# A change to a kernel

A Trainium2 kernel in Tile. Each change is traced through the code before it is run; then its result is given, and at the end why.

## The inputs

From the reference program:

~~~python
D_MODEL = 1024
BATCH = 1
SEQ = 256
DEPTH = 1
ATTN_HEADS = 8
ATTN_HEAD_DIM = 64
ATTN_WIDTH = ATTN_HEADS * ATTN_HEAD_DIM
MOBA_BLOCK = 256
MOBA_TOPK = 3
MOBA_Q_BLOCK = 64
REL_BUCKETS = 32
REL_MAX_DISTANCE = 128
DN_HEADS = 4
DN_HEAD_K = 128
DN_HEAD_V = 128
DN_QK_WIDTH = DN_HEADS * DN_HEAD_K
DN_V_WIDTH = DN_HEADS * DN_HEAD_V
DN_CONV_WIDTH = 4
DN_CONV_CH = 2 * DN_QK_WIDTH + DN_V_WIDTH
DN_CHUNK = 64
D_MIX = ATTN_WIDTH + DN_V_WIDTH
IN_COLS = 4 * ATTN_WIDTH + DN_CONV_CH + DN_V_WIDTH + 2 * DN_HEADS
EPS = 1e-6
kernel_name = "hymba_moba_gated_deltanet_layer"
_drawn_inputs = setup_inputs
def setup_inputs(seed: int = 0) -> dict:
    key = jax.random.key(seed)
    ks = jax.random.split(key, 12)
    f32 = jnp.float32
    x = jax.random.normal(ks[0], (BATCH, SEQ, D_MODEL), f32)
    rel_bias = 0.5 * jax.random.normal(ks[1], (REL_BUCKETS, ATTN_HEADS), f32)
    norm_w = 1.0 + 0.02 * jax.random.normal(ks[2], (DEPTH, D_MODEL), f32)
    w_in = jax.random.normal(ks[3], (DEPTH, D_MODEL, IN_COLS), f32) * D_MODEL ** -0.5
    q_norm_w = 1.0 + 0.02 * jax.random.normal(ks[4], (DEPTH, ATTN_HEAD_DIM), f32)
    k_norm_w = 1.0 + 0.02 * jax.random.normal(ks[5], (DEPTH, ATTN_HEAD_DIM), f32)
    conv_w = jax.random.normal(ks[6], (DEPTH, DN_CONV_WIDTH, DN_CONV_CH), f32) * DN_CONV_WIDTH ** -0.5
    a_log = jnp.log(jax.random.uniform(ks[7], (DEPTH, DN_HEADS), f32, minval=1.0, maxval=16.0))
    dt = jnp.exp(jax.random.uniform(ks[8], (DEPTH, DN_HEADS), f32,
                                    minval=math.log(1e-3), maxval=math.log(1e-1)))
    dt_bias = dt + jnp.log(-jnp.expm1(-dt))
    dn_norm_w = 1.0 + 0.02 * jax.random.normal(ks[9], (DEPTH, DN_HEAD_V), f32)
    w_out = jax.random.normal(ks[10], (DEPTH, D_MIX, D_MODEL), f32) * D_MIX ** -0.5
    return {"x": x, "rel_bias": rel_bias, "norm_w": norm_w, "w_in": w_in,
            "q_norm_w": q_norm_w, "k_norm_w": k_norm_w, "conv_w": conv_w,
            "a_log": a_log, "dt_bias": dt_bias, "dn_norm_w": dn_norm_w, "w_out": w_out}
def setup_inputs(seed=0):
    import zlib
    import numpy as np
    out = dict(_drawn_inputs(seed))
    spreads = {}
    factors = {'norm_w': 4.033, 'q_norm_w': 8.0, 'k_norm_w': 8.0, 'dn_norm_w': 19.623, 'rel_bias': 5.633}
    for name, (base, spread) in spreads.items():
        noise = np.random.default_rng([zlib.crc32(name.encode()), seed]).standard_normal(out[name].shape)
        drawn = base * np.exp(spread * noise) if base else spread * noise
        out[name] = __import__('jax').numpy.asarray(drawn.astype(out[name].dtype))
    for name, factor in factors.items():
        out[name] = (out[name] * factor).astype(out[name].dtype)
    return out
~~~

## The kernel

This version passes the check below.

~~~python
import math
from contextlib import ExitStack
import concourse.bass as bass
import concourse.tile as tile
from concourse import mybir
from concourse._compat import with_exitstack
F32 = mybir.dt.float32
F32R = mybir.dt.float32r
AF = mybir.ActivationFunctionType
ALU = mybir.AluOpType
AX = mybir.AxisListType
P = 128
S = 256
D = 1024
KT = 8
AH = 8
AD = 64
DH = 4
DK = 128
EPS = 1e-6
NEG = -1e30
ZC = 520
C_ID, C_MN, C_U, C_ND = range(4)
P_NW, P_CW, P_DNW, P_QW, P_KW, P_AL, P_DT, P_HF = 0, 8, 56, 57, 58, 59, 63, 67
P_COLS = 68
CSK, SQA, PY, PN, CVB, PW, W_NORM2, NS, NWARM = 7, (0, 1, 2, 3), (), (), 5, (), 3, 5, 7
LD, LS, PRI = 7, 4, 100
OUTS = ((0, 2), (0, 0), (1, 2), (1, 0), (0, 3), (1, 3), (0, 1), (1, 1))
WAITS = {
    ("attention", 0): 1, ("attention", 1): 1, ("attention", 2): 4, ("attention", 3): 1, ("attention", 4): 6,
    ("attention", 5): 1, ("attention", 6): 1, ("attention", 7): 1, ("attention", 8): 4, ("base0", 0): 1,
    ("base0", 1): 47, ("base0", 2): 2, ("base0", 3): 2, ("base0", 4): 6, ("base0", 5): 4, ("base0", 6): 1,
    ("base0", 7): 2, ("base0", 8): 1, ("base1", 0): 1, ("base1", 1): 29, ("base1", 2): 1, ("base1", 3): 3,
    ("base1", 4): 1, ("base1", 5): 1, ("base1", 6): 9, ("base1", 7): 2, ("base1", 8): 1, ("bias", 0): 5,
    ("bias", 1): 1, ("gates", 0): 1, ("gates", 1): 17, ("gates", 2): 2, ("gates", 3): 1, ("head0", 0): 4,
    ("head0", 1): 2, ("head0", 2): 1, ("head1", 0): 1, ("head1", 1): 3, ("head1", 2): 18, ("head2", 0): 1,
    ("head2", 1): 3, ("head2", 2): 1, ("head3", 0): 1, ("head3", 1): 4, ("head3", 2): 2, ("head4", 0): 1,
    ("head4", 1): 14, ("head4", 2): 6, ("head5", 0): 1, ("head5", 1): 24, ("head5", 2): 2, ("head6", 0): 1,
    ("head6", 1): 24, ("head6", 2): 3, ("head7", 0): 1, ("head7", 1): 23, ("head7", 2): 7, ("heads00", 0): 4,
    ("heads00", 1): 5, ("heads01", 0): 7, ("heads01", 1): 1, ("heads10", 0): 1, ("heads10", 1): 8,
    ("heads11", 0): 1, ("heads11", 1): 7, ("norm", 0): 1, ("norm", 1): 4, ("norm", 2): 3, ("prep0", 0): 1,
    ("prep0", 1): 5, ("prep0", 2): 3, ("prep0", 3): 1, ("prep0", 4): 1, ("prep0", 5): 1, ("prep0", 6): 1,
    ("prep0", 7): 1, ("prep0", 8): 9, ("prep2", 0): 1, ("prep2", 1): 1, ("prep2", 2): 13, ("prep2", 3): 2,
    ("prep2", 4): 1, ("prep2", 5): 1, ("prep2", 6): 1, ("prep2", 7): 1, ("prep2", 8): 10, ("scan0", 0): 1,
    ("scan0", 1): 12, ("scan0", 2): 1, ("scan0", 3): 13, ("scan0", 4): 9, ("scan0", 5): 21, ("scan1", 0): 1,
    ("scan1", 1): 3, ("scan1", 2): 1, ("scan1", 3): 3, ("scan1", 4): 1, ("scan1", 5): 3, ("scan2", 0): 12,
    ("scan2", 1): 1, ("scan2", 2): 1, ("scan2", 3): 2, ("scan2", 4): 2, ("scan2", 5): 5, ("scan3", 0): 1,
    ("scan3", 1): 22, ("scan3", 2): 6, ("scan3", 3): 14, ("scan3", 4): 1, ("scan3", 5): 5,
}
SEGS = (2, 0, 1, 3)
W_NORM, W_BA, W_PREP, W_BASE, W_LV, W_SC, W_Y, W_QK, W_SM, W_PT, W_HD, NH = 7, 16, 4, 34, 2, 3, 5, 6, 2, 2, 3, 4
@with_exitstack
def tile_hymba_layer(ctx: ExitStack, tc: tile.TileContext, xt, wz, wdn, wat, wout, rb, cst, oneh, out):
    nc = tc.nc
    PE, ACT, DVE, POOL = nc.tensor, nc.scalar, nc.vector, nc.gpsimd
    ctx.enter_context(tc.manual_schedule(engines={mybir.EngineType.PE}))
    cp = ctx.enter_context(tc.tile_pool(name="cp", bufs=1))
    wp = ctx.enter_context(tc.tile_pool(name="wp", bufs=4))
    rp = ctx.enter_context(tc.tile_pool(name="rp", bufs=2))
    pp = ctx.enter_context(tc.tile_pool(name="pp", bufs=1, space=bass.MemoryType.PSUM))
    dr = ctx.enter_context(tc.tile_pool(name="dr", bufs=1, space=bass.MemoryType.DRAM))
    def new(shape, name, dt=F32):
        return cp.tile(shape, dt, name=name, tag=name)
    def rot(shape, name, tag, bufs=2, dt=F32):
        return rp.tile(shape, dt, name=name, tag=tag, bufs=bufs)
    psum = [pp.tile([P, 512], F32, name=f"ps{i}", tag=f"ps{i}") for i in range(8)]
    free = list(psum)
    done = {"scan": 0, "att": 0, "T": 0, "vz": 0}
    streams = []
    keep = [2]
    def grab():
        while len(free) <= keep[0]:
            yield
        return free.pop(0)
    def start(name, gen, wait=1):
        streams.append([gen, WAITS.get((name, 0), wait), name, 0])
    def advance():
        for s in list(streams):
            s[1] -= 1
            if s[1] <= 0:
                try:
                    with tc.high_priority(PRI):
                        w = next(s[0])
                    if w is None:
                        s[1] = 1
                    else:
                        s[3] += 1
                        s[1] = WAITS.get((s[2], s[3]), w)
                except StopIteration:
                    streams.remove(s)
    nosync = mybir.DependencyInfo(mybir.DependencyClass.NoSync, mybir.DependencyReason.DATA)
    def after(a, b):
        tc.add_manual_dep(a.ins, b.ins.name, nosync, reason="activation table order")
        return a
    table = [ACT.preload_act_table_set("natural_log_exp_and_others"), 0, 0]
    group = []
    def act(*a, **k):
        i = after(ACT.activation(*a, **k), table[0])
        group.append(i)
        return i
    def new_table(name):
        i = ACT.preload_act_table_set(name)
        for j in group:
            after(i, j)
        group.clear()
        table[0] = i
    def rsqrt(y, m):
        POOL.tensor_tensor(out=y, in0=m, in1=mhalf.to_broadcast(list(m.shape)), op=ALU.pow)
    ones = new([P, P], "ones")
    DVE.memset(ones, 1.0)
    mhalf = new([P, 1], "mhalf")
    POOL.memset(mhalf, -0.5)
    for _ in range(NWARM):
        PE.matmul(psum[7][:, :P], lhsT=ones, rhs=ones, start=True, stop=True)
    px = new([P, P_COLS + KT * S], "px")
    pr = px[:, 0:P_COLS]
    x = px[:, P_COLS:].rearrange("p (k s) -> p k s", k=KT)
    cs = new([P, 3, P], "cs")
    cs2 = pr[:, P_HF:P_HF + 1]
    ident = cs[:, C_ID, :]
    U = cs[:, C_U, :]
    WB = 1024
    chunks = ([(f"z{i}", wz[i], ZC) for i in range(KT)]
              + [(f"d{i}", wdn[i], 1024) for i in range(12)]
              + [(f"a{s}{i}", wat[4 * s + i], 1024) for hf in range(2) for s in SEGS for i in (2 * hf, 2 * hf + 1)]
              + [(f"o{mh}{n}", wout[4 * mh + n], 1024) for mh, n in OUTS])
    raws, halves = [], []
    def parts(i, n):
        return [slice(0, n)] if i else [slice(0, S), slice(S, n)]
    def load():
        if len(raws) < len(chunks):
            name, src, n = chunks[len(raws)]
            t = wp.tile([P, WB], F32, name=f"wr_{name}", tag="wr", bufs=4)
            for r in parts(len(raws), n):
                nc.sync.dma_start(t[:, r], src[:, r])
            raws.append(t)
    def split():
        if len(halves) < len(chunks):
            name, _, n = chunks[len(halves)]
            raw = raws[len(halves)]
            h = wp.tile([P, WB], F32R, name=f"wh_{name}", tag="wh", bufs=4)
            l = wp.tile([P, WB], F32R, name=f"wl_{name}", tag="wl", bufs=4)
            eng = POOL if len(halves) in PW else DVE
            for r in parts(len(halves), n):
                ACT.copy(h[:, r], raw[:, r])
                eng.tensor_tensor(out=l[:, r], in0=raw[:, r], in1=h[:, r].bitcast(F32), op=ALU.subtract)
            halves.append((h, l))
    def chunk(i):
        while len(raws) < min(i + LD, len(chunks)):
            load()
        while len(halves) < min(i + LS, len(chunks)):
            split()
        return halves[i]
    for k in range(KT):
        r = slice(P_COLS + k * S if k else 0, P_COLS + (k + 1) * S)
        nc.sync.dma_start(px[:, r], xt[:, r])
        load()
        if k == CSK:
            nc.sync.dma_start(cs, cst[:, 0:3, :])
    xh = new([P, KT, S], "xh", F32R)
    xl = new([P, KT, S], "xl", F32R)
    yh = new([P, 8, S], "yh", F32R)
    yl = new([P, 8, S], "yl", F32R)
    rtok = new([P, 2], "rtok")
    rhalf = new([P, 2], "rhalf")
    emt = new([P, 2], "emt")
    rbc = new([P, S], "rbc")
    zd = new([P, 2, 512], "zd")
    bt = new([P, 4, 2], "bt")
    G = new([P, 8], "G")
    eG = new([P, 8], "eG")
    neG = new([P, 8], "neG")
    eD = new([P, 8], "eD")
    E = rot([P, 8, P], "E", "E", 1)
    kq = [new([P, 2, S], f"kq{h}") for h in range(DH)]
    vc = [rot([P, S], f"vc{h}", "vc", 4) for h in range(DH)]
    LT = new([P, 8, P], "LT")
    aT = new([P, 8, P], "aT")
    ktok = new([P, DH, P], "ktok")
    vt = new([P, DH, 2, P], "vt")
    eq = new([P, DH, 2], "eq")
    cv = new([P, DH, 2], "cv")
    cvd = new([P, DH, 2], "cvd")
    M = new([64, 8, 64], "M")
    MT = new([P, 8, P], "MT")
    Mts = [new([P, 4, 32], f"Mt{g}") for g in range(2)]
    for t in (M, MT):
        POOL.memset(t, 0.0)
    for t in Mts:
        nc.gpsimd.dma_start(t, cst[:, C_ND, :])
    qT = new([P, 4, S], "qT")
    kT = new([P, 4, S], "kT")
    V = new([P, 2, 512], "V")
    T = new([P, AH, S], "T")
    qkw = new([P, 1], "qkw")
    def gemm(ps, xs, w, k, c, cols, first, last):
        xa, xb = (t[:, k, c * P:(c + 1) * P] for t in xs)
        wh, wl = w
        PE.matmul(ps, lhsT=xa, rhs=wh[:, cols], start=first, stop=False)
        PE.matmul(ps, lhsT=xb, rhs=wh[:, cols], start=False, stop=False)
        PE.matmul(ps, lhsT=xa, rhs=wl[:, cols], start=False, stop=last)
    def two(t):
        return t.rearrange("p (c d) -> p c d", c=2)
    def xsplit(k):
        w = pr[:, P_NW + k:P_NW + k + 1]
        ACT.activation(xh[:, k, :], x[:, k, :], AF.Copy, scale=w)
        DVE.scalar_tensor_tensor(out=xl[:, k, :], in0=x[:, k, :], scalar=w, in1=xh[:, k, :].bitcast(F32),
                                 op0=ALU.mult, op1=ALU.subtract)
    def norm():
        ps = yield from grab1()
        for i in range(4):
            sq = rot([P, 2, S], f"sq{i}", "k2", 4)
            xi = x[:, 2 * i:2 * i + 2, :]
            if i in SQA:
                ACT.activation(sq, xi, AF.Square)
            else:
                POOL.tensor_tensor(out=sq, in0=xi, in1=xi, op=ALU.mult)
            sqs.append(sq)
        for i, j in ((0, 1), (2, 3), (0, 2)):
            DVE.tensor_tensor(out=sqs[i], in0=sqs[i], in1=sqs[j], op=ALU.add)
        sq = sqs[0]
        DVE.tensor_tensor(out=sq[:, 0, :], in0=sq[:, 0, :], in1=sq[:, 1, :], op=ALU.add)
        yield W_NORM
        for c in range(2):
            PE.matmul(ps[:, c:c + 1], lhsT=sqs[0][:, 0, c * P:(c + 1) * P], rhs=ones[:, 0:1], start=True, stop=True)
        m = new([P, 2], "mtok")
        DVE.tensor_scalar(out=m, in0=ps[:, 0:2], scalar1=1.0 / D, scalar2=EPS, op0=ALU.mult, op1=ALU.add)
        rsqrt(rtok, m)
        done["rtok"] = 1
        DVE.tensor_scalar(out=rhalf, in0=rtok, scalar1=0.5, scalar2=None, op0=ALU.mult)
        DVE.tensor_scalar(out=emt, in0=m, scalar1=EPS, scalar2=None, op0=ALU.mult)
        yield W_NORM2
        for c in range(2):
            PE.matmul(ps[:, S + c * P:S + (c + 1) * P], lhsT=rtok[:, c:c + 1].to_broadcast([P, P]), rhs=ident, start=True,
                      stop=True)
        ACT.copy(rbc, ps[:, S:])
        free.append(ps)
        table[2] = 1
        convs()
    sqs = []
    def gates(zb):
        while "rtok" not in done:
            yield
        ba = new([P, 2, 8], "ba")
        for c in range(2):
            ACT.activation(ba[:, c, :], zb[2][:, c * S:c * S + 8], AF.Copy, scale=rtok[:, c:c + 1])
        for c in range(2):
            ACT.activation(zd[:, c, 0:248], zb[2][:, c * S + 8:(c + 1) * S], AF.Copy, scale=rtok[:, c:c + 1])
            ACT.activation(zd[:, c, 248:512], zb[c][:, 0:264], AF.Copy, scale=rtok[:, c:c + 1])
        free.extend(zb)
        beta = new([P, 2, 4], "beta")
        act(beta, ba[:, :, 0:4], AF.Exp, scale=-1.0)
        DVE.tensor_scalar(out=beta, in0=beta, scalar1=1.0, scalar2=None, op0=ALU.add)
        DVE.reciprocal(beta, beta)
        eal = new([P, 4], "eal")
        act(eal, pr[:, P_AL:P_AL + 4], AF.Exp)
        xa = new([P, 2, 4], "xa")
        DVE.tensor_tensor(out=xa, in0=ba[:, :, 4:8], in1=pr[:, P_DT:P_DT + 4].unsqueeze(1).to_broadcast([P, 2, 4]),
                          op=ALU.add)
        ab = new([P, 2, 4], "ab")
        DVE.scalar_tensor_tensor(out=ab, in0=xa, scalar=-1.0, in1=xa, op0=ALU.mult, op1=ALU.max)
        ea = new([P, 2, 4], "ea")
        act(ea, ab, AF.Exp, scale=-1.0)
        ua = new([P, 2, 4], "ua")
        DVE.tensor_scalar(out=ua, in0=ea, scalar1=1.0, scalar2=None, op0=ALU.add)
        ln1 = new([P, 2, 4], "ln1")
        act(ln1, ua, AF.Ln)
        rs1 = new([P, 2, 4], "rs1")
        DVE.scalar_tensor_tensor(out=rs1, in0=ua, scalar=1.0, in1=ea, op0=ALU.subtract, op1=ALU.subtract)
        DVE.reciprocal(ua, ua)
        DVE.tensor_tensor(out=rs1, in0=rs1, in1=ua, op=ALU.mult)
        DVE.tensor_tensor(out=ln1, in0=ln1, in1=rs1, op=ALU.subtract)
        DVE.scalar_tensor_tensor(out=ln1, in0=xa, scalar=0.0, in1=ln1, op0=ALU.max, op1=ALU.add)
        g = new([P, 4, 2], "g")
        DVE.scalar_tensor_tensor(out=g.rearrange("p h c -> p c h"), in0=ln1, scalar=-1.0,
                                 in1=eal.unsqueeze(1).to_broadcast([P, 2, 4]), op0=ALU.mult, op1=ALU.mult)
        g8 = g.rearrange("p h c -> p (h c)")
        DVE.tensor_copy(bt.rearrange("p h c -> p c h"), beta)
        yield W_BA
        gp = yield from grab()
        gb = yield from grab()
        PE.matmul(gp[:, 0:8], lhsT=U, rhs=g8, start=True, stop=True)
        PE.matmul(gp[:, 8:16], lhsT=ones, rhs=g8, start=True, stop=True)
        DVE.tensor_copy(G, gp[:, 0:8])
        act(eG, G, AF.Exp)
        DVE.tensor_tensor(out=eD, in0=gp[:, 8:16], in1=G, op=ALU.subtract)
        act(eD, eD, AF.Exp)
        DVE.tensor_scalar(out=neG, in0=eG, scalar1=-1.0, scalar2=None, op0=ALU.mult)
        for hh in range(2):
            b = (gb, gp)[hh]
            for u in range(4 * hh, 4 * hh + 4):
                o = (u % 4) * P
                PE.matmul(b[:, o:o + P], lhsT=g8[:, u:u + 1].to_broadcast([P, P]), rhs=U, start=True, stop=True)
            for u in range(4 * hh, 4 * hh + 4):
                o = (u % 4) * P
                DVE.scalar_tensor_tensor(out=E[:, u, :], in0=b[:, o:o + P], scalar=G[:, u:u + 1], in1=cs[:, C_MN, :],
                                         op0=ALU.subtract, op1=ALU.add)
            act(E[:, 4 * hh:4 * hh + 4, :], E[:, 4 * hh:4 * hh + 4, :], AF.Exp)
            free.append(b)
            yield 1
        new_table("silu_and_others")
        for c in range(2):
            act(zd[:, c, :], zd[:, c, :], AF.Silu)
        table[1] = 1
        flush()
    def bias():
        rbt = new([33, 8], "rbt")
        oht = rot([33, 384], "oht", "k2", 4)
        nc.gpsimd.dma_start(oht, oneh)
        POOL.memset(rbt, NEG)
        nc.gpsimd.dma_start(rbt[0:32, :], rb)
        yield 8
        b = yield from grab()
        PE.matmul(b[0:8, :384], lhsT=rbt, rhs=oht, start=True, stop=True)
        brow = rot([8, 384], "brow", "k2", 4)
        ACT.copy(brow, b[0:8, :384])
        free.append(b)
        bd = dr.tile([32, 8, 384], F32, name="bd")
        nc.gpsimd.dma_start(bd.rearrange("r h m -> h r m"), brow.unsqueeze(1).to_broadcast([8, 32, 384]))
        for i in range(4):
            nc.gpsimd.dma_start(T[32 * i:32 * i + 32], bass.AP(tensor=bd.tensor, offset=bd.offset + 127 - 32 * i,
                                                               ap=[[8 * 384 - 1, 32], [384, AH], [1, S]]))
    def conv(n, ps):
        h, w = n // 3, n % 3
        o = P_CW + 4 * n
        a = rot([P, S], f"cv{n}", "cv", CVB)
        src = rot([P, S], f"un{n}", "xr", 2)
        DVE.tensor_tensor(out=src, in0=ps[:, :S], in1=rbc, op=ALU.mult)
        free.append(ps)
        ACT.mul(a, src, pr[:, o + 3:o + 4])
        for j in (2, 1, 0):
            DVE.scalar_tensor_tensor(out=a[:, 3 - j:], in0=src[:, 0:S - 3 + j], scalar=pr[:, o + j:o + j + 1],
                                     in1=a[:, 3 - j:], op0=ALU.mult, op1=ALU.add)
        late.append((kq[h][:, w, :] if w < 2 else vc[h], a))
        flush()
    late, early = [], []
    def convs():
        while early and table[2]:
            conv(*early.pop(0))
    def flush():
        while late and table[1]:
            act(*late.pop(0), AF.Silu)
    def prep(hp, n, ps):
        conv(n, ps)
        if hp == 2:
            new_table("exp_and_others")
        yield W_PREP
        heads = (hp, hp + 1)
        hs = slice(hp, hp + 2)
        ss = rot([P, 2, 4], f"ss{hp}", "ss")
        for h in heads:
            t = yield from grab()
            for w in range(2):
                for c in range(2):
                    o = (2 * w + c) * P
                    PE.transpose(t[:, o:o + P], kq[h][:, w, c * P:(c + 1) * P], ident)
            for j in range(4):
                jk = rot([P, P], f"js{h}{j}", "jk")
                ACT.activation(jk, t[:, j * P:(j + 1) * P], AF.Square, accum_out=ss[:, h - hp, j:j + 1])
            ACT.copy(ktok[:, h, :], t[:, 0:P])
            free.append(t)
            yield 1
        sk = rot([P, 4], f"sk{hp}", "sk")
        sk2 = sk.rearrange("p (h c) -> p h c", c=2)
        DVE.tensor_scalar(out=sk2, in0=ss[:, :, 0:2], scalar1=EPS, scalar2=None, op0=ALU.add)
        DVE.tensor_scalar(out=eq[:, hs, :], in0=ss[:, :, 2:4], scalar1=EPS, scalar2=EPS * DK, op0=ALU.add, op1=ALU.mult)
        rk = rot([P, 2, 2], f"rk{hp}", "rk")
        rsqrt(rk.rearrange("p h c -> p (h c)"), sk)
        DVE.tensor_tensor(out=cv[:, hs, :], in0=rk, in1=bt[:, hs, :], op=ALU.mult)
        sj = rot([P, 2, 2], f"sj{hp}", "sj")
        DVE.tensor_tensor(out=sj, in0=cv[:, hs, :], in1=rk, op=ALU.mult)
        irk = rot([P, 2, 2], f"irk{hp}", "irk")
        DVE.tensor_tensor(out=irk, in0=rk, in1=sk2, op=ALU.mult)
        DVE.tensor_tensor(out=cvd[:, hs, :], in0=sj, in1=eD[:, 2 * hp:2 * hp + 4].rearrange("p (h c) -> p h c", c=2),
                          op=ALU.mult)
        yield 2
        for h in heads:
            kk = yield from grab()
            for c in range(2):
                PE.matmul(kk[:, c * S:(c + 1) * S], lhsT=kq[h][:, 0, c * P:(c + 1) * P],
                          rhs=kq[h][:, 0:2, c * P:(c + 1) * P], start=True, stop=True)
            for c in range(2):
                u = 2 * h + c
                DVE.scalar_tensor_tensor(out=LT[:, u, :], in0=kk[:, c * S:c * S + P], scalar=sj[:, h - hp, c:c + 1],
                                         in1=E[:, u, :], op0=ALU.mult, op1=ALU.mult)
            for c in range(2):
                u = 2 * h + c
                DVE.scalar_tensor_tensor(out=aT[:, u, :], in0=kk[:, c * S + P:(c + 1) * S],
                                         scalar=rk[:, h - hp, c:c + 1], in1=E[:, u, :], op0=ALU.mult, op1=ALU.mult)
            free.append(kk)
            yield 1
        start(f"base{hp // 2}", base(hp // 2))
        for h in heads:
            t = yield from grab()
            for c in range(2):
                PE.transpose(t[:, c * P:(c + 1) * P], vc[h][:, c * P:(c + 1) * P], ident)
            for c in range(2):
                ACT.mul(vt[:, h, c, :], t[:, c * P:(c + 1) * P], irk[:, h - hp, c:c + 1])
            free.append(t)
            yield 1
    def base(gq):
        us = slice(4 * gq, 4 * gq + 4)
        pk = rot([P, 16, 4], f"pk{gq}", "pk")
        for q in range(4):
            r = slice(32 * q, 32 * q + 32)
            DVE.scalar_tensor_tensor(out=pk[r].rearrange("p i u -> p u i"), in0=LT[r, us, 32 * q + 16:32 * q + 32],
                                     scalar=cs2[r, 0:1], in1=LT[r, us, 32 * q:32 * q + 16], op0=ALU.mult, op1=ALU.add)
        Lb = rot([P, 16, 32], f"Lb{gq}", "Lb", 1)
        DVE.transpose(Lb, pk.unsqueeze(3).to_broadcast([P, 16, 4, 8]))
        Mt = Mts[gq]
        tm = rot([P, 4, 16], f"tm{gq}", "tm")
        def ap(t, offset, *dims):
            return bass.AP(tensor=t.tensor, offset=t.offset + offset, ap=[list(t.ap[0])] + [list(d) for d in dims])
        for r in range(15):
            w, nc_ = 15 - r, r // 8 + 1
            t = ap(tm, 0, (32, 2), (16, nc_), (1, w))
            m = ap(Mt, r + 1, (80, 2), (32, nc_), (1, w))
            DVE.tensor_tensor(out=t, in0=ap(Lb, 32 * (r + 1) + r, (16, 2), (0, nc_), (32, w)),
                              in1=ap(Mt, r, (80, 2), (32, nc_), (0, w)), op=ALU.mult)
            DVE.tensor_tensor(out=m, in0=m, in1=t, op=ALU.subtract)
        Mp = rot([P, 4, 4, 8], f"Mp{gq}", "Mp")
        DVE.transpose(Mp.rearrange("p u c g -> p c u g"), Mt)
        Mp = Mp.rearrange("p u c g -> p u (c g)")
        for q in range(4):
            r = slice(32 * q, 32 * q + 32)
            DVE.transpose(MT[r, us, r], Mp[r])
        yield W_BASE
        yield from levels(gq, Mp)
    def levels(gq, Mp):
        us = slice(4 * gq, 4 * gq + 4)
        uu = range(4 * gq, 4 * gq + 4)
        b = yield from grab()
        b32 = b.rearrange("p (z u i) -> p z u i", z=4, i=32)
        qs = q0, q1, q2, q3 = tuple(slice(32 * q, 32 * q + 32) for q in range(4))
        for i, u in enumerate(uu):
            for r in qs:
                PE.matmul(b32[r, 2, i, 0:16], lhsT=LT[r, u, r], rhs=Mp[r, i, 0:16], start=True, stop=True)
        X16 = rot([P, 4, 16], f"X16{gq}", "X16")
        ACT.mul(X16, b32[:, 2, :, 0:16], cs2[:, 0:1])
        yield W_LV
        for i, u in enumerate(uu):
            for q, r in enumerate(qs):
                PE.matmul(b32[r, 3, i, 0:16], lhsT=MT[r, u, r], rhs=X16[r, i, :], start=True, stop=True)
            for q, r in enumerate(qs):
                PE.matmul(b32[32 * q:32 * q + 16, 3, i, 16:32], lhsT=X16[r, i, :], rhs=MT[r, u, 32 * q + 16:32 * q + 32],
                          start=True, stop=True)
        DVE.tensor_tensor(out=Mp[:, :, 0:16], in0=Mp[:, :, 0:16], in1=b32[:, 3, :, 0:16], op=ALU.subtract)
        for q in range(4):
            r = slice(32 * q, 32 * q + 16)
            o = MT[r, us, 32 * q + 16:32 * q + 32]
            if q % 2:
                ACT.mul(o, b32[r, 3, :, 16:32], -1.0)
            else:
                DVE.tensor_scalar(out=o, in0=b32[r, 3, :, 16:32], scalar1=-1.0, scalar2=None, op0=ALU.mult)
        for q in range(2):
            POOL.tensor_copy(M[qs[q], us, qs[q]], Mp[qs[q]])
        yield W_LV
        for i, u in enumerate(uu):
            for r, c in ((q0, q1), (q2, q3)):
                PE.matmul(b32[c, 0, i, :], lhsT=LT[r, u, c], rhs=Mp[r, i, :], start=True, stop=True)
        X32 = rot([P, 4, 32], f"X32{gq}", "X32")
        ACT.copy(X32[q1], b32[q1, 0])
        DVE.tensor_copy(X32[q3], b32[q3, 0])
        yield W_LV
        for i, u in enumerate(uu):
            PE.matmul(b32[q1, 1, i, :], lhsT=MT[q1, u, q1], rhs=X32[q1, i, :], start=True, stop=True)
            PE.matmul(b32[q2, 1, i, :], lhsT=X32[q3, i, :], rhs=MT[q3, u, q3], start=True, stop=True)
            PE.matmul(b32[q0, 1, i, :], lhsT=X32[q1, i, :], rhs=MT[q1, u, q1], start=True, stop=True)
        DVE.tensor_scalar(out=M[q1, us, q0], in0=b32[q1, 1], scalar1=-1.0, scalar2=None, op0=ALU.mult)
        ACT.mul(MT[q2, us, q3], b32[q2, 1], -1.0)
        ACT.mul(MT[q0, us, q1], b32[q0, 1], -1.0)
        yield W_LV
        b64 = b.rearrange("p (z u i) -> p z u i", z=2, i=64)
        for i, u in enumerate(uu):
            for c in (q2, q3):
                PE.matmul(b64[c, 1, i, :], lhsT=LT[0:64, u, c], rhs=M[:, u, :], start=True, stop=True)
        X64 = rot([P, 4, 64], f"X64{gq}", "k2", 4)
        ACT.copy(X64[64:128], b64[64:128, 1])
        yield W_LV
        for i, u in enumerate(uu):
            for c, o in ((q0, 0), (q1, 32)):
                PE.matmul(b64[c, 0, i, :], lhsT=X64[64:128, i, o:o + 32], rhs=MT[64:128, u, 64:128], start=True, stop=True)
        ACT.mul(MT[0:64, us, 64:128], b64[0:64, 0], -1.0)
        free.append(b)
        yield W_LV
        start(f"scan{2 * gq}", scan(2 * gq))
        yield 1
        start(f"scan{2 * gq + 1}", scan(2 * gq + 1))
    def scan(h):
        u0, u1 = 2 * h, 2 * h + 1
        while h >= 2 and ("scan", h - 2) not in done:
            yield
        b = yield from grab()
        pA, pB, pC, pD = (b[:, i * P:(i + 1) * P] for i in range(4))
        PE.matmul(pA, lhsT=MT[:, u0, :], rhs=vt[:, h, 0, :], start=True, stop=True)
        v0 = rot([P, P], f"v0{h}", "v0")
        v0d = rot([P, P], f"v0d{h}", "v0d")
        ACT.mul(v0d, pA, cvd[:, h, 0:1])
        DVE.tensor_scalar(out=v0, in0=pA, scalar1=cv[:, h, 0:1], scalar2=None, op0=ALU.mult)
        yield W_SC
        PE.matmul(pB, lhsT=ktok[:, h, :], rhs=v0d, start=True, stop=True)
        PE.matmul(pC, lhsT=aT[:, u0, :], rhs=v0, start=True, stop=True)
        S0 = rot([P, P], f"S0{h}", "S0")
        ACT.copy(S0, pB)
        o = rot([P, 2, P], f"o{h}", "o")
        so = rot([P, 2], f"so{h}", "so")
        def sumsq(c):
            jk = rot([P, P], f"jo{h}{c}", "jk")
            DVE.tensor_tensor_reduce(out=jk, in0=o[:, c, :], in1=o[:, c, :], scale=1.0, scalar=0.0, op0=ALU.mult,
                                     op1=ALU.add, accum_out=so[:, c:c + 1])
        ACT.copy(o[:, 0, :], pC)
        sumsq(0)
        yield W_SC
        PE.matmul(pA, lhsT=kq[h][:, 0, P:], rhs=S0, start=True, stop=True)
        PE.matmul(pD, lhsT=kq[h][:, 1, P:], rhs=S0, start=True, stop=True)
        r1 = rot([P, P], f"r1{h}", "r1")
        DVE.scalar_tensor_tensor(out=r1, in0=pA, scalar=neG[:, u1:u1 + 1], in1=vt[:, h, 1, :],
                                 op0=ALU.mult, op1=ALU.add)
        qs = rot([P, P], f"qs{h}", "qs")
        ACT.mul(qs, pD, eG[:, u1:u1 + 1])
        yield W_SC
        PE.matmul(pB, lhsT=MT[:, u1, :], rhs=r1, start=True, stop=True)
        v1 = rot([P, P], f"v1{h}", "v1")
        ACT.mul(v1, pB, cv[:, h, 1:2])
        yield W_SC
        PE.matmul(pC, lhsT=aT[:, u1, :], rhs=v1, start=True, stop=True)
        DVE.tensor_tensor(out=o[:, 1, :], in0=pC, in1=qs, op=ALU.add)
        sumsq(1)
        DVE.scalar_tensor_tensor(out=so, in0=so, scalar=1.0 / DK, in1=eq[:, h, :], op0=ALU.mult, op1=ALU.add)
        ro = rot([P, 2], f"ro{h}", "ro")
        rsqrt(ro, so)
        yd = rot([P, 2, P], f"yd{h}", "yd")
        for c in range(2):
            DVE.scalar_tensor_tensor(out=yd[:, c, :], in0=o[:, c, :], scalar=ro[:, c:c + 1],
                                     in1=zd[:, c, h * P:(h + 1) * P], op0=ALU.mult, op1=ALU.mult)
        yield W_Y
        for c in range(2):
            PE.transpose(b[:, c * P:(c + 1) * P], yd[:, c, :], ident)
        ACT.activation(yh[:, 4 + h, :], b[:, 0:S], AF.Copy, scale=pr[:, P_DNW:P_DNW + 1])
        DVE.scalar_tensor_tensor(out=yl[:, 4 + h, :], in0=b[:, 0:S], scalar=pr[:, P_DNW:P_DNW + 1],
                                 in1=yh[:, 4 + h, :].bitcast(F32), op0=ALU.mult, op1=ALU.subtract)
        free.append(b)
        done["scan"] += 1
        done["scan", h] = 1
    def heads4(seg, hf, ps):
        sq = rot([P, 8, AD], f"sqa{seg}{hf}", "qk", 3)
        ACT.activation(sq.rearrange("p h d -> p (h d)"), ps, AF.Square)
        s8 = rot([P, 8], f"s8{seg}{hf}", "s8")
        DVE.tensor_reduce(out=s8, in_=sq, axis=AX.X, op=ALU.add)
        s82 = s8.rearrange("p (c h) -> p c h", c=2)
        DVE.scalar_tensor_tensor(out=s82, in0=s82, scalar=1.0 / AD, in1=emt.unsqueeze(2).to_broadcast([P, 2, 4]),
                                 op0=ALU.mult, op1=ALU.add)
        r8 = rot([P, 8], f"r8{seg}{hf}", "r8")
        rsqrt(r8, s8)
        qn = rot([P, 2, S], f"qn{seg}{hf}", "qk", 3)
        DVE.tensor_tensor(out=qn.rearrange("p c (h d) -> p (c h) d", h=4), in0=ps.rearrange("p (h d) -> p h d", h=8),
                          in1=r8.unsqueeze(2).to_broadcast([P, 8, AD]), op=ALU.mult)
        free.append(ps)
        yield W_QK
        t = yield from grab()
        for j in range(2):
            for c in range(2):
                o = (2 * j + c) * P
                PE.transpose(t[:, o:o + P], qn[:, c, j * P:(j + 1) * P], ident)
        js = slice(2 * hf, 2 * hf + 2)
        tv = t.rearrange("p (j t) -> p j t", j=2)
        if seg == 0:
            ACT.mul(qT[:, js, :], tv, qkw)
        else:
            ACT.copy(kT[:, js, :], tv)
        free.append(t)
        done["T"] += 1
    nm = new([P, AH, 2], "nm")
    sme = new([P, AH, 2], "sme")
    rsm = new([P, AH, 2], "rsm")
    pair, za = {}, []
    def head(h):
        pa, of = h // 2, AD * (h % 2)
        while h >= NH and ("att", h - NH) not in done:
            yield
        b = yield from grab()
        for c in range(2):
            PE.matmul(b[:, c * P:c * P + (c + 1) * P], lhsT=qT[of:of + AD, pa, c * P:(c + 1) * P],
                      rhs=kT[of:of + AD, pa, 0:(c + 1) * P], start=True, stop=True)
        pb = rot([P, 384], f"pb{h}", "pb", 3)
        for c in range(2):
            w = (c + 1) * P
            r = slice(c * P, c * P + w)
            DVE.tensor_tensor_reduce(out=pb[:, r], in0=b[:, r], in1=T[:, h, S - w:S], scale=-1.0, scalar=3e38,
                                     op0=ALU.add, op1=ALU.min, accum_out=nm[:, h, c:c + 1])
            act(pb[:, r], pb[:, r], AF.Exp, bias=nm[:, h, c:c + 1], scale=-1.0, accum_out=sme[:, h, c:c + 1])
        DVE.reciprocal(rsm[:, h, :], sme[:, h, :])
        for c in range(2):
            r = slice(c * P, (2 * c + 1) * P)
            if c in PN:
                ACT.mul(pb[:, r], pb[:, r], rsm[:, h, c:c + 1])
            else:
                DVE.tensor_scalar(out=pb[:, r], in0=pb[:, r], scalar1=rsm[:, h, c:c + 1], scalar2=None, op0=ALU.mult)
        yield W_SM
        for j in range(3):
            PE.transpose(b[:, j * P:(j + 1) * P], pb[:, j * P:(j + 1) * P], ident)
        pT = rot([P, 384], f"pT{h}", "pT", 4)
        ACT.copy(pT, b[:, 0:384])
        if pa not in pair:
            pair[pa] = (h, pT, b)
            return
        free.append(b)
        yield W_PT
        while done["vz"] < 2 + 2 * (h // 4):
            yield
        other, pT2, b = pair[pa]
        two_heads = [(g, t, b[AD * (g % 2):AD * (g % 2) + AD, :], slice(g * AD, (g + 1) * AD))
                     for g, t in ((other, pT2), (h, pT))]
        for g, t, av, gs in two_heads:
            PE.matmul(av[:, 0:S], lhsT=V[:, 0, gs], rhs=t[:, 0:S], start=True, stop=False)
        for g, t, av, gs in two_heads:
            PE.matmul(av[:, P:S], lhsT=V[:, 1, gs], rhs=t[:, S:], start=False, stop=True)
        y = rot([P, S], f"ya{pa}", "ya")
        DVE.tensor_tensor(out=y, in0=b[:, 0:S], in1=za[0][:, pa, :], op=ALU.mult)
        free.append(b)
        ACT.copy(yh[:, pa, :], y)
        (POOL if pa in PY else DVE).tensor_tensor(out=yl[:, pa, :], in0=y, in1=yh[:, pa, :].bitcast(F32), op=ALU.subtract)
        for g in (other, h):
            done["att"] += 1
            done["att", g] = 1
    def attention():
        for h in range(AH):
            while done["T"] < 2 + 2 * (h // 4):
                yield
            start(f"head{h}", head(h))
            yield W_HD
    def products():
        i = 0
        def dn(ps, w, wk, k, first, last):
            PE.matmul(ps, lhsT=w[0][:, wk], rhs=xh[:, k, :], start=first, stop=False)
            PE.matmul(ps, lhsT=w[0][:, wk], rhs=xl[:, k, :], start=False, stop=False)
            PE.matmul(ps, lhsT=w[1][:, wk], rhs=xh[:, k, :], start=False, stop=last)
        zb = []
        for _ in range(3):
            zb.append((yield from grab1()))
        for k in range(KT):
            xsplit(k)
            w = chunk(k)
            if k == NS:
                start("norm", norm())
                advance()
            for c in range(2):
                gemm(zb[2][:, c * S:(c + 1) * S], (xh, xl), w, k, c, slice(0, S), k == 0 and c == 0, k == KT - 1 and c == 1)
            yield
            for c in range(2):
                gemm(zb[c][:, :264], (xh, xl), w, k, c, slice(S, ZC), k == 0, k == KT - 1)
            yield
        start("gates", gates(zb))
        start("bias", bias())
        for n in range(12):
            w = chunk(8 + n)
            ps = yield from grab1()
            for k in range(KT):
                dn(ps[:, :S], w, slice(k * P, (k + 1) * P), k, k == 0, k == KT - 1)
                if k % 2:
                    yield
            if n % 6 == 5:
                start(f"prep{n // 3 - 1}", prep(n // 3 - 1, n, ps))
            else:
                early.append((n, ps))
                convs()
        start("attention", attention())
        n = 20
        for hf in range(2):
            cols = slice(hf * S, (hf + 1) * S)
            for seg in SEGS:
                ps = yield from grab1()
                for i in range(2):
                    w = chunk(n)
                    n += 1
                    for j in range(4):
                        k = 4 * i + j
                        for c in range(2):
                            first, last = k == 0 and c == 0, k == KT - 1 and c == 1
                            if seg == 3:
                                dn(ps[:, c * S:(c + 1) * S], w, slice(j * S + c * P, j * S + (c + 1) * P), k, first, last)
                            else:
                                gemm(ps[:, c * S:(c + 1) * S], (xh, xl), w, k, c, slice(j * S, (j + 1) * S), first, last)
                        yield
                if seg < 2:
                    start(f"heads{seg}{hf}", heads4(seg, hf, ps))
                elif seg == 2:
                    for c in range(2):
                        ACT.mul(V[:, c, cols], ps[:, c * S:(c + 1) * S], rhalf[:, c:c + 1])
                    free.append(ps)
                else:
                    if not za:
                        za.append(rot([P, 4, S], "za", "Lb", 1))
                    zs = rot([P, 2, S], f"zs{hf}", "k2", 4)
                    DVE.tensor_tensor(out=zs, in0=two(ps), in1=rbc.unsqueeze(1).to_broadcast([P, 2, S]), op=ALU.mult)
                    free.append(ps)
                    ez = rot([P, 2, S], f"ez{hf}", "k2", 4)
                    act(ez, zs, AF.Tanh, scale=0.5)
                    DVE.scalar_tensor_tensor(out=za[0][:, 2 * hf:2 * hf + 2, :], in0=ez, scalar=1.0, in1=zs, op0=ALU.add,
                                             op1=ALU.mult)
                done["vz"] += seg >= 2
        po, ot = {}, {}
        def acc(mh, m):
            if mh == 1 and m == 3:
                return po[1][2][:, 0:S]
            return po[mh][m // 2][:, (m % 2) * S:(m % 2 + 1) * S]
        def oproj(mh, n, m, w, first, last):
            ps = acc(mh, m)
            alone = mh == 1 and m > 1
            for j in range(2):
                k = 2 * (2, 3, 0, 1)[n] + j
                o = slice(j * 512 + m * P, j * 512 + (m + 1) * P)
                PE.matmul(ps, lhsT=w[0][:, o], rhs=yh[:, k, :], start=(first and j == 0 and (m % 2 == 0 or alone)), stop=False)
                PE.matmul(ps, lhsT=w[0][:, o], rhs=yl[:, k, :], start=False, stop=False)
                PE.matmul(ps, lhsT=w[1][:, o], rhs=yh[:, k, :], start=False, stop=(last and j == 1 and (m % 2 == 1 or alone)))
        keep[0] = 0
        for i, (mh, n) in enumerate(OUTS):
            first = mh not in po
            last = (mh, n) == [t for t in OUTS if t[0] == mh][-1]
            if first:
                po[mh] = []
                for _ in range(2 + mh):
                    po[mh].append((yield from grab1()))
            while not all(d in done for d in ((("scan", 0), ("scan", 1)), (("scan", 2), ("scan", 3)), [("att", h) for h in range(4)],
                                              [("att", h) for h in range(4, AH)])[n]):
                yield
            w = chunk(36 + i)
            for m in range(4):
                oproj(mh, n, m, w, first, last)
                yield
                if last:
                    cc = (m,) if mh == 1 and m > 1 else (m - 1, m) if m % 2 else ()
                    for c in cc:
                        if mh not in ot:
                            ot[mh] = wp.tile([P, 4, S], F32, name=f"ot{mh}", tag="wr", bufs=4)
                        DVE.tensor_tensor(out=ot[mh][:, c, :], in0=acc(mh, c), in1=x[:, 4 * mh + c, :], op=ALU.add)
                    if cc:
                        (nc.sync, nc.scalar)[m % 2].dma_start(out[:, 4 * mh + cc[0]:4 * mh + m + 1, :],
                                                              ot[mh][:, cc[0]:m + 1, :])
    def grab1():
        while not free:
            yield
        return free.pop(0)
    DVE.scalar_tensor_tensor(out=qkw, in0=pr[:, P_QW:P_QW + 1], scalar=AD ** -0.5, in1=pr[:, P_KW:P_KW + 1],
                             op0=ALU.mult, op1=ALU.mult)
    for n, _ in enumerate(products()):
        advance()
        assert n < 2000
    assert not streams
def _constants(np):
    i = np.arange(P)
    cst = np.zeros((P, 4, P), np.float32)
    cst[:, C_ID] = np.eye(P)
    cst[:, C_MN] = np.where(i[:, None] > i[None, :], NEG, 0.0)
    cst[:, C_U] = (i[:, None] <= i[None, :])
    nd = np.zeros((P, 4, 32), np.float32)
    for p in range(P):
        for c in range(4):
            nd[p, c, 8 * c + p % 8] = 1.0
    cst[:, C_ND] = nd.reshape(P, P)
    n = 255 - np.arange(384)
    m = np.maximum(n, 1).astype(np.float32)
    large = 16 + (np.log(m / np.float32(16)) / np.float32(math.log(8.0)) * np.float32(16)).astype(np.int32)
    bk = np.where(n < 16, n, np.minimum(large, 31))
    bk = np.where(n < 0, 32, bk)
    oneh = (np.arange(33)[:, None] == bk[None, :]).astype(np.float32)
    return cst, oneh
def kernel(x, rel_bias, norm_w, w_in, q_norm_w, k_norm_w, conv_w, a_log, dt_bias, dn_norm_w, w_out):
    import numpy as np
    import concourse.bacc as _bacc
    from concourse.bass_utils import run_bass_kernel_spmd
    f = np.ascontiguousarray
    x, rel_bias, norm_w, w_in, q_norm_w, k_norm_w, conv_w, a_log, dt_bias, dn_norm_w, w_out = (
        np.asarray(a) for a in (x, rel_bias, norm_w, w_in, q_norm_w, k_norm_w, conv_w, a_log, dt_bias, dn_norm_w, w_out))
    w3 = w_in[0].reshape(KT, P, -1)
    idx = [(2560, 2048, 3072)[w] + 128 * h for h in range(DH) for w in range(3)]
    wz = f(np.concatenate([w3[:, :, 4096:4104], w3[:, :, 3584:4096]], axis=2))
    wdn = f(np.stack([w3[:, :, o:o + 128].transpose(1, 0, 2).reshape(P, 1024) for o in idx]))
    wat = f(np.stack([w3[4 * i:4 * i + 4, :, 256 * s:256 * s + 256].transpose(1, 0, 2).reshape(P, 1024)
                      for s in range(8) for i in range(2)]))
    wo3 = w_out[0].reshape(4, 2, P, D)
    wo = f(np.stack([wo3[n, :, :, 512 * m:512 * m + 512].transpose(1, 0, 2).reshape(P, 1024)
                     for m in range(2) for n in (2, 3, 0, 1)]))
    cw = conv_w[0]
    cidx = [(512, 0, 1024)[w] + 128 * h for h in range(DH) for w in range(3)]
    par = f(np.concatenate(
        [norm_w[0].reshape(KT, P).T]
        + [cw[:, o:o + 128].T for o in cidx]
        + [dn_norm_w[0][:, None], np.tile(q_norm_w[0], 2)[:, None], np.tile(k_norm_w[0], 2)[:, None],
           np.tile(a_log[0][None], (P, 1)), np.tile(dt_bias[0][None], (P, 1)),
           (np.arange(P)[:, None] % 32 >= 16).astype(np.float32)], axis=1))
    xt = f(np.concatenate([par, x[0].T.reshape(KT, P, S).transpose(1, 0, 2).reshape(P, KT * S)], axis=1))
    cst, oneh = _constants(np)
    arrays = {"xt": xt, "wz": wz, "wdn": wdn, "wat": wat, "wout": wo, "rb": f(rel_bias),
              "cst": cst, "oneh": oneh}
    nc = _bacc.Bacc("TRN2", target_bir_lowering=False, num_devices=1)
    aps = {k: nc.dram_tensor(k, a.shape, mybir.dt.from_np(a.dtype), kind="ExternalInput").ap() for k, a in arrays.items()}
    out = nc.dram_tensor("out_t", [P, KT, S], F32, kind="ExternalOutput").ap()
    with tile.TileContext(nc, schedule_with_timeline_sim=True) as tc:
        tile_hymba_layer(tc, out=out, **aps)
    r = run_bass_kernel_spmd(nc, [arrays], core_ids=[0])
    o = r.results[0]["out_t"]
    return f(o.transpose(1, 0, 2).reshape(D, S).T)[None]
~~~

## The check

Each version is built for the chip and then run in the instruction-level simulator with its race detector on. The run must end, and the outputs must be finite and agree with the reference within bounds. A version can fail by a data race, a semaphore race, a deadlock, NaN or inf, wrong values, a read of memory that it has not written, or a refusal by the build. The simulator fills memory that was never written with NaN and refuses most reads of bytes that still belong to an earlier tile. Tile gives a tile its slot at its first write; tiles of one tag take their slots in the order in which the code first writes them, while other ready work may be reordered; a deadlock over slots is found when the kernel is built. The race detector takes semaphore waits and drains, with what follows from them, as order. Queue order serves between TensorE's matmuls and transposes, except in the row-tile case below; on another engine it does not order a compute instruction's write after an earlier compute instruction's read, whatever the distance. It also counts as data races, when nothing orders them, two engines on one PSUM bank and 32-partition quadrant, reads included; two matmuls from different row tiles of one tiling mode into one bank and quadrant; and two Pool instructions in which different Q7 cores both read or both write the same 16 partitions, the cores being counted from each operand's start partition. A wait on an engine's compute instruction covers its earlier compute instructions. Most reads of SBUF or PSUM bytes last written under another tensor's name are refused, padding included.

## Change 1, to the kernel above

~~~diff
--- before.py
+++ after.py
@@ -19,11 +19,12 @@
 DK = 128
 EPS = 1e-6
 NEG = -1e30
-ZC = 520
+ZC, ND0 = 264, 6
+ZW = ZC + 128 * ND0
 C_ID, C_MN, C_U, C_ND = range(4)
 P_NW, P_CW, P_DNW, P_QW, P_KW, P_AL, P_DT, P_HF = 0, 8, 56, 57, 58, 59, 63, 67
 P_COLS = 68
-CSK, SQA, PY, PN, CVB, PW, W_NORM2, NS, NWARM = 7, (0, 1, 2, 3), (), (), 5, (), 3, 5, 7
+CSK, SQA, PY, PN, CVB, PW, W_NORM2, NS, NWARM = 7, (0, 1, 2, 3), (), (), 6, (), 3, 5, 7
 LD, LS, PRI = 7, 4, 100
 OUTS = ((0, 2), (0, 0), (1, 2), (1, 0), (0, 3), (1, 3), (0, 1), (1, 1))
 WAITS = {
@@ -50,7 +51,7 @@
 SEGS = (2, 0, 1, 3)
 W_NORM, W_BA, W_PREP, W_BASE, W_LV, W_SC, W_Y, W_QK, W_SM, W_PT, W_HD, NH = 7, 16, 4, 34, 2, 3, 5, 6, 2, 2, 3, 4
 @with_exitstack
-def tile_hymba_layer(ctx: ExitStack, tc: tile.TileContext, xt, wz, wdn, wat, wout, rb, cst, oneh, out):
+def tile_hymba_layer(ctx: ExitStack, tc: tile.TileContext, xt, wz, wzz, wdn, wat, wout, rb, cst, oneh, out):
     nc = tc.nc
     PE, ACT, DVE, POOL = nc.tensor, nc.scalar, nc.vector, nc.gpsimd
     ctx.enter_context(tc.manual_schedule(engines={mybir.EngineType.PE}))
@@ -119,14 +120,15 @@
     cs2 = pr[:, P_HF:P_HF + 1]
     ident = cs[:, C_ID, :]
     U = cs[:, C_U, :]
-    WB = 1024
-    chunks = ([(f"z{i}", wz[i], ZC) for i in range(KT)]
-              + [(f"d{i}", wdn[i], 1024) for i in range(12)]
+    WB = ZW
+    chunks = ([(f"z{i}", wz[i], ZW) for i in range(KT)]
+              + [(f"y{i}", wzz[i], 1024) for i in range(2)]
+              + [(f"d{i}", wdn[i - ND0], 1024) for i in range(ND0, 12)]
               + [(f"a{s}{i}", wat[4 * s + i], 1024) for hf in range(2) for s in SEGS for i in (2 * hf, 2 * hf + 1)]
               + [(f"o{mh}{n}", wout[4 * mh + n], 1024) for mh, n in OUTS])
     raws, halves = [], []
     def parts(i, n):
-        return [slice(0, n)] if i else [slice(0, S), slice(S, n)]
+        return [slice(0, n)] if i else [slice(0, ZC), slice(ZC, ZC + 384), slice(ZC + 384, n)]
     def load():
         if len(raws) < len(chunks):
             name, src, n = chunks[len(raws)]
@@ -243,10 +245,9 @@
             yield
         ba = new([P, 2, 8], "ba")
         for c in range(2):
-            ACT.activation(ba[:, c, :], zb[2][:, c * S:c * S + 8], AF.Copy, scale=rtok[:, c:c + 1])
-        for c in range(2):
-            ACT.activation(zd[:, c, 0:248], zb[2][:, c * S + 8:(c + 1) * S], AF.Copy, scale=rtok[:, c:c + 1])
-            ACT.activation(zd[:, c, 248:512], zb[c][:, 0:264], AF.Copy, scale=rtok[:, c:c + 1])
+            ACT.activation(ba[:, c, :], zb[c][:, 0:8], AF.Copy, scale=rtok[:, c:c + 1])
+        for c in range(2):
+            ACT.activation(zd[:, c, 0:S], zb[c][:, 8:ZC], AF.Copy, scale=rtok[:, c:c + 1])
         free.extend(zb)
         beta = new([P, 2, 4], "beta")
         act(beta, ba[:, :, 0:4], AF.Exp, scale=-1.0)
@@ -300,9 +301,16 @@
             yield 1
         new_table("silu_and_others")
         for c in range(2):
-            act(zd[:, c, :], zd[:, c, :], AF.Silu)
+            act(zd[:, c, 0:S], zd[:, c, 0:S], AF.Silu)
         table[1] = 1
         flush()
+    def gate2(ps):
+        while not table[1]:
+            yield
+        for c in range(2):
+            act(zd[:, c, S:], ps[:, c * S:(c + 1) * S], AF.Silu, scale=rtok[:, c:c + 1])
+        free.append(ps)
+        yield 1
     def bias():
         rbt = new([33, 8], "rbt")
         oht = rot([33, 384], "oht", "k2", 4)
@@ -320,13 +328,14 @@
         for i in range(4):
             nc.gpsimd.dma_start(T[32 * i:32 * i + 32], bass.AP(tensor=bd.tensor, offset=bd.offset + 127 - 32 * i,
                                                                ap=[[8 * 384 - 1, 32], [384, AH], [1, S]]))
-    def conv(n, ps):
+    def conv(n, ps, bank):
         h, w = n // 3, n % 3
         o = P_CW + 4 * n
         a = rot([P, S], f"cv{n}", "cv", CVB)
         src = rot([P, S], f"un{n}", "xr", 2)
-        DVE.tensor_tensor(out=src, in0=ps[:, :S], in1=rbc, op=ALU.mult)
-        free.append(ps)
+        DVE.tensor_tensor(out=src, in0=ps, in1=rbc, op=ALU.mult)
+        if bank is not None:
+            free.append(bank)
         ACT.mul(a, src, pr[:, o + 3:o + 4])
         for j in (2, 1, 0):
             DVE.scalar_tensor_tensor(out=a[:, 3 - j:], in0=src[:, 0:S - 3 + j], scalar=pr[:, o + j:o + j + 1],
@@ -340,8 +349,7 @@
     def flush():
         while late and table[1]:
             act(*late.pop(0), AF.Silu)
-    def prep(hp, n, ps):
-        conv(n, ps)
+    def prep(hp):
         if hp == 2:
             new_table("exp_and_others")
         yield W_PREP
@@ -635,9 +643,12 @@
             PE.matmul(ps, lhsT=w[0][:, wk], rhs=xh[:, k, :], start=first, stop=False)
             PE.matmul(ps, lhsT=w[0][:, wk], rhs=xl[:, k, :], start=False, stop=False)
             PE.matmul(ps, lhsT=w[1][:, wk], rhs=xh[:, k, :], start=False, stop=last)
-        zb = []
-        for _ in range(3):
+        zb, db = [], []
+        for _ in range(2):
             zb.append((yield from grab1()))
+        for _ in range(ND0 // 2):
+            db.append((yield from grab1()))
+        tiles = [db[n // 2][:, (n % 2) * S:(n % 2 + 1) * S] for n in range(ND0)]
         for k in range(KT):
             xsplit(k)
             w = chunk(k)
@@ -645,27 +656,39 @@
                 start("norm", norm())
                 advance()
             for c in range(2):
-                gemm(zb[2][:, c * S:(c + 1) * S], (xh, xl), w, k, c, slice(0, S), k == 0 and c == 0, k == KT - 1 and c == 1)
+                gemm(zb[c][:, :ZC], (xh, xl), w, k, c, slice(0, ZC), k == 0, k == KT - 1)
             yield
-            for c in range(2):
-                gemm(zb[c][:, :264], (xh, xl), w, k, c, slice(S, ZC), k == 0, k == KT - 1)
-            yield
+            for n in range(ND0):
+                dn(tiles[n], w, slice(ZC + n * P, ZC + (n + 1) * P), k, k == 0 and n % 2 == 0, k == KT - 1 and n % 2 == 1)
+                if n % 2:
+                    yield
         start("gates", gates(zb))
         start("bias", bias())
-        for n in range(12):
-            w = chunk(8 + n)
+        for n in range(ND0):
+            early.append((n, tiles[n], db[n // 2] if n % 2 else None))
+        convs()
+        start("prep0", prep(0))
+        ps = yield from grab1()
+        for i in range(2):
+            w = chunk(KT + i)
+            for j in range(4):
+                k = 4 * i + j
+                for c in range(2):
+                    gemm(ps[:, c * S:(c + 1) * S], (xh, xl), w, k, c, slice(j * S, (j + 1) * S), k == 0 and c == 0,
+                         k == KT - 1 and c == 1)
+                yield
+        start("gate2", gate2(ps))
+        for n in range(ND0, 12):
+            w = chunk(KT + 2 + n - ND0)
             ps = yield from grab1()
             for k in range(KT):
                 dn(ps[:, :S], w, slice(k * P, (k + 1) * P), k, k == 0, k == KT - 1)
                 if k % 2:
                     yield
-            if n % 6 == 5:
-                start(f"prep{n // 3 - 1}", prep(n // 3 - 1, n, ps))
-            else:
-                early.append((n, ps))
-                convs()
+            conv(n, ps[:, :S], ps)
+        start("prep2", prep(2))
         start("attention", attention())
-        n = 20
+        n = KT + 2 + 12 - ND0
         for hf in range(2):
             cols = slice(hf * S, (hf + 1) * S)
             for seg in SEGS:
@@ -714,6 +737,7 @@
                 PE.matmul(ps, lhsT=w[0][:, o], rhs=yl[:, k, :], start=False, stop=False)
                 PE.matmul(ps, lhsT=w[1][:, o], rhs=yh[:, k, :], start=False, stop=(last and j == 1 and (m % 2 == 1 or alone)))
         keep[0] = 0
+        base_o = n
         for i, (mh, n) in enumerate(OUTS):
             first = mh not in po
             last = (mh, n) == [t for t in OUTS if t[0] == mh][-1]
@@ -724,7 +748,7 @@
             while not all(d in done for d in ((("scan", 0), ("scan", 1)), (("scan", 2), ("scan", 3)), [("att", h) for h in range(4)],
                                               [("att", h) for h in range(4, AH)])[n]):
                 yield
-            w = chunk(36 + i)
+            w = chunk(base_o + i)
             for m in range(4):
                 oproj(mh, n, m, w, first, last)
                 yield
@@ -774,8 +798,9 @@
         np.asarray(a) for a in (x, rel_bias, norm_w, w_in, q_norm_w, k_norm_w, conv_w, a_log, dt_bias, dn_norm_w, w_out))
     w3 = w_in[0].reshape(KT, P, -1)
     idx = [(2560, 2048, 3072)[w] + 128 * h for h in range(DH) for w in range(3)]
-    wz = f(np.concatenate([w3[:, :, 4096:4104], w3[:, :, 3584:4096]], axis=2))
-    wdn = f(np.stack([w3[:, :, o:o + 128].transpose(1, 0, 2).reshape(P, 1024) for o in idx]))
+    wz = f(np.concatenate([w3[:, :, 4096:4104], w3[:, :, 3584:3840]] + [w3[:, :, o:o + 128] for o in idx[:ND0]], axis=2))
+    wzz = f(np.stack([w3[4 * i:4 * i + 4, :, 3840:4096].transpose(1, 0, 2).reshape(P, 1024) for i in range(2)]))
+    wdn = f(np.stack([w3[:, :, o:o + 128].transpose(1, 0, 2).reshape(P, 1024) for o in idx[ND0:]]))
     wat = f(np.stack([w3[4 * i:4 * i + 4, :, 256 * s:256 * s + 256].transpose(1, 0, 2).reshape(P, 1024)
                       for s in range(8) for i in range(2)]))
     wo3 = w_out[0].reshape(4, 2, P, D)
@@ -791,7 +816,7 @@
            (np.arange(P)[:, None] % 32 >= 16).astype(np.float32)], axis=1))
     xt = f(np.concatenate([par, x[0].T.reshape(KT, P, S).transpose(1, 0, 2).reshape(P, KT * S)], axis=1))
     cst, oneh = _constants(np)
-    arrays = {"xt": xt, "wz": wz, "wdn": wdn, "wat": wat, "wout": wo, "rb": f(rel_bias),
+    arrays = {"xt": xt, "wz": wz, "wzz": wzz, "wdn": wdn, "wat": wat, "wout": wo, "rb": f(rel_bias),
               "cst": cst, "oneh": oneh}
     nc = _bacc.Bacc("TRN2", target_bir_lowering=False, num_devices=1)
     aps = {k: nc.dram_tensor(k, a.shape, mybir.dt.from_np(a.dtype), kind="ExternalInput").ap() for k, a in arrays.items()}
~~~

### Trace

Step 1. The hunks in order.
- Constants: `ZC` 520 to 264, new `ND0 = 6`, `ZW` = 264 + 768 = 1032, `CVB` 5 to 6 (tag `cv`).
- Signature: `wzz` input added.
- Chunks: `WB` = 1032 (tags `wr`, `wh`, `wl`); list is z0-7, y0-1, d6-11, a, o; `parts` cuts chunk 0 into three.
- `gates`: reads two banks, fills `zd[:, c, 0:256]` only; Silu narrowed to that half.
- `gate2`: new stream, writes `zd[:, c, S:]` and frees its bank.
- `conv`: takes a PSUM slice and a bank that may be None.
- `prep`: no longer calls `conv`.
- `products`: two `zb` and three `db` banks; six convs, `start("prep0", prep(0))`, then the gate2 product, then d6-11, `prep2`, attention.
- Chunk indices: 22 before attention, `base_o` for the outputs.
- Host: `wz`, `wzz`, `wdn` repacked, array added. `WAITS` is not touched.

Step 2. Host layouts. `wz` has 8 + 256 + 6·128 = 1032 columns, equal to `ZW`. `wzz[i]` has 4·256 = 1024 columns; the kernel slices `j * S`. `wdn` holds `idx[6:]`, read as `wdn[i - ND0]`. Chunk numbers: z 0-7, y 8-9, d 10-15, so `KT + 2 + n - ND0` runs 10 to 15. Attention starts at 8+2+6 = 16, and the new `n = KT + 2 + 12 - ND0` gives 16. After 16 attention chunks `base_o` = 32, the first o chunk. `base_o = n` stands before the loop that rebinds `n`. Indices agree.

Step 3. SBUF space, with per-partition padding to 32 B. `wp`: 12·4128 = 49536. `cp`: large tiles 98576, 16 padding on `px`, small tiles 1024, giving 99616. `rp`: E 4096, vc 4096, k2 8192, cv 6144, xr 2048, jk 1024, the five small prep tags 320, pk 512, Lb 4096, tm 512, Mp 1024, X16 512, X32 1024, v0/v0d/S0 3072, o 2048, so and ro 128, r1/qs/v1 3072, yd 2048, qk 6144, s8 and r8 128, pb 4608, pT 6144, ya 2048, giving 63040. Total 212192 against about 208 KiB. The Trainium skill's SBUF page gives about 208 KiB usable, so this fits by about 600 B as far as printed.

Step 4. Two accumulation groups share each `db` bank. At k = 0, n = 0: `first` is true, which clears the bank's bits and writes columns 0-255. At n = 1 `first` is false, the bits of columns 256-511 are clear, and the matmul overwrites. At k = 3 all accumulate. At k = 7, n = 1 `last` is true. The PSUM page allows exactly this, with the start flag only on the first matmul of the bank. `zb[c]` takes 264 columns alone in its bank. The gate2 bank starts only at k = 0, c = 0. All sound.

Step 5. Is `rbc` ready when `convs()` is called? There are now 1 + 3 = 4 yields per k. `norm` starts at k = 5 and runs at the explicit `advance()`, then waits `("norm", 1)` = 4: it resumes on the fourth yield of k = 5. `("norm", 2)` = 3 brings it to the third yield of k = 6, where `rbc` is written, its bank freed and `table[2] = 1`. So at loop end `rbc` and `rtok` are written, and three banks are free.

Step 6. The convs. `convs()` emits n = 0..5 at once. Odd n frees its bank, so free goes 3 to 6. Each conv ends with `late.append((kq[h]..., a))` and `flush()`. `flush` runs only `while late and table[1]`. `table[1]` starts at 0 and is set only near the end of `gates`. So six Silu copies stay queued and six `cv` buffers are held; with `CVB` = 6 there is no slot deadlock. But `kq[0]`, `kq[1]`, `vc[0]`, `vc[1]` have not been written by anything emitted so far.

Step 7. When do those writes come, against the reads in `prep0`? Before the loop of gate2 matmuls, the streams are gates (wait 1), bias (wait 5), prep0 (wait 1). The gate2 bank is taken, leaving 5 free.
- Advance 1: `gates` finds `rtok`, frees `zb` (free 7), emits up to `yield W_BA`; its counter becomes `("gates", 1)` = 17. `prep0` runs to `yield W_PREP`; its counter becomes `("prep0", 1)` = 5.
- Advances 2 to 5: `bias` resumes once at 5; prep0 counts down.
- Advance 6: `prep0` resumes, `grab()` passes with 7 > 2, and it emits `PE.transpose(t[:, o:o + P], kq[h][:, w, c * P:(c + 1) * P], ident)` for h = 0.
- Advance 18: `gates` resumes; with `("gates", 2)` = 2 and `("gates", 3)` = 1 it sets `table[1] = 1` at advance 21 and only there calls `flush()`.

The transposes therefore precede the Silu writes of `kq[0]` by 15 advances in the traced order.

Step 8. Could something make prep0 wait? `prep` contains no test of `table[1]` or `late`; the only gates are `yield W_PREP` and `grab()`. Dependencies come from traced accesses, so a read with no earlier write gets no edge to the later one. TensorE is manually scheduled, which keeps the transposes in emitted order. Formerly `prep0` started after 6·4 = 24 advances, past the 21 that `gates` needs; moving the start removed that margin.

Step 9. Further reads of the same kind. prep0's third resume, `("prep0", 2)` = 3, is at advance 9; from `("prep0", 3)` = 1 it goes on at 10. It then computes `cvd` from `eD`, which `gates` writes at advance 18 at the earliest, and soon multiplies by `E`, likewise unwritten. `bt` is written at advance 1 and is fine.

Step 10. Remaining places. `gate2` waits on `table[1]` and scales by `rtok`, written long before; its two Silu writes fill `zd[:, c, S:]`, read only by scans 2 and 3. Its PSUM read on ScalarE is legal. `conv(n, ps[:, :S], ps)` for n = 6..11 comes after `table[1]` for the most part, and `late` drains in order. n = 6 ends at advance 12, so it still queues a seventh `cv` tile while the six are held. `flush` is traced only at advance 21, so that tile's first write is traced before the releases of `late`. This is a possible slot cycle too, as each old buffer's reader is traced later; whether the build meets it first depends on code not printed.

Step 11. Weighing. On every schedule, the first transposes in `prep0` read `kq[0]` at advance 6 with no write before them, the write coming at advance 21. That is a read of never-written memory. The seventh `cv` tile might give an allocation deadlock or an overlap instead, and NaN downstream is the same fault met later. The forecast is a failure by an unwritten read.

Verdict before the run: it reads memory that it has not written, or goes out of bounds (chance of passing: 3 in 100).

### Result

The version produced NaN or inf.

~~~text
NonfiniteError: ps5_76 has 16384 nan elements, 100%
~~~

## Trying a fix

Steps 7 and 8 already found this fault. The 16384 NaN elements are one 128×128 transpose. `ps5_76` names bank 5, which the free list gives to `prep0` at advance 6, before `kq[0]` is written at advance 21. `prep` must wait for `table[1]`, which also covers the unwritten `eD` and `E` of step 9.

~~~diff
--- before.py
+++ after.py
@@ -351,4 +351,6 @@
             act(*late.pop(0), AF.Silu)
     def prep(hp):
+        while not table[1]:
+            yield
         if hp == 2:
             new_table("exp_and_others")
~~~

At advance 21 `gates` flushes nine Silu writes before `prep0` is visited, so its transposes, `eD` and `E` follow their writers. A plain yield consumes no `WAITS` index. `gates` needs two banks at advance 18 and six are free. The seventh `cv` tile was already traced before the flush in a version that built. The remaining risks are later bank or slot orders, since `base0` moves nearer to `base1`, and the SBUF margin of about 600 B, which stays as it was. Chance of passing: 88 in 100.

The patched version passed the check.

The run confirms that the NaN is gone and that the build, the slots and the SBUF margin hold; the patched version was not run on a chip. The patch cures the fault: the `kq` reads are now traced after their writes. It gives up most of `prep0`'s early start, and as the test stands before `yield W_PREP`, the transposes come at advance 26, not 21. `prep2` starts after `table[1]` is set, so no second place needs mending.

## Why change 1 failed

Two rules decide: Tile orders a read only after writes already traced, as step 8 says, and the simulator fills never-written memory with NaN, as the check says.

In the original kernel nothing in `prep` tested for the writes either. The same transposes were protected only by starting `prep0` after 24 advances, past 21.

A chip would be harmed: nothing orders the transposes after the Silu writes, so they take whatever SBUF holds and the values are wrong (not run).

The trace in hindsight. Steps 7 and 8 decided it. The fault is the one traced, but the result reports NaN in PSUM, which step 11 placed as "the same fault met later", not the refused read of the verdict.

Step 1 is false in "22 before attention": `KT + 2 + 12 - ND0` is 16, as step 2 counts.

Step 10 is false in "comes after `table[1]` for the most part": convs 6, 7 and 8 are traced after advances 12, 16 and 20, all before 21, so it is three of six.

Its "possible slot cycle" was left to unprinted builder code. The result settles it: the program was built and ran. The patched version keeps `CVB` = 6 and those convs, and passes, so it has no such fault. The SBUF total of step 3, 212192, recounts correctly, and the build accepted it.

To carry over. When a change starts a generator stream earlier, recount the advance at which each of its operands is first written, including writes deferred in a list such as `late`, because a read traced before its write gets no edge that makes it wait for that write.
